# A change to a kernel

A Trainium2 kernel in Tile. Each change is traced through the code before it is run; then its result is given, and at the end why.

## The inputs

From the reference program:

~~~python
D_MODEL = 1024
BATCH = 1
SEQ = 1024
DEPTH = 1
DEC_BATCH = 8
DEC_SEQ = 4
PAST_LEN = 512
PAGE_SIZE = 128
MIX_WIDTH = D_MODEL
ATTN_WIDTH = MIX_WIDTH // 2
SSM_WIDTH = MIX_WIDTH - ATTN_WIDTH
HEAD_DIM = 64
N_HEADS = ATTN_WIDTH // HEAD_DIM
SSM_GROUP = 16
N_GROUPS = SSM_WIDTH // SSM_GROUP
STATE_DIM = 64
D_FF = 4 * D_MODEL
PLE_DIM = 256
Q_BLOCK = 128
IN_WIDTH = 3 * ATTN_WIDTH + N_HEADS + SSM_WIDTH
ALPHA = (2.0 * DEPTH) ** 0.25
BETA = (8.0 * DEPTH) ** -0.25
LN_EPS = 1e-5
FGATE_BIAS = 3.0
DT_MIN = 1e-3
DT_MAX = 1e-1
NEG_INF = -1e30
kernel_name = "fox_s5_parallel_heads_deepnorm_step"
~~~

The reference program's inputs, by name, type and shape:

~~~text
x_prompt: float32 [1, 1024, 1024]
x_sample: float32 [8, 4, 1024]
cache_k: float32 [1, 40, 128, 8, 64]
cache_v: float32 [1, 40, 128, 8, 64]
cache_logf: float32 [1, 40, 128, 8]
state_re: float32 [1, 8, 32, 64]
state_im: float32 [1, 8, 32, 64]
page_table: int32 [8, 4]
p_prompt: float32 [1, 1, 1024, 256]
p_sample: float32 [1, 8, 4, 256]
ln_in_g: float32 [1024]
ln_in_b: float32 [1024]
w_in: float32 [1, 1024, 2056]
b_f: float32 [1, 8]
lam_re: float32 [1, 32, 64]
lam_im: float32 [1, 32, 64]
log_dt: float32 [1, 32]
b_re: float32 [1, 32, 64, 16]
b_im: float32 [1, 32, 64, 16]
c_re: float32 [1, 32, 16, 64]
c_im: float32 [1, 32, 16, 64]
d_skip: float32 [1, 32, 16]
w_glu: float32 [1, 512, 512]
b_glu: float32 [1, 512]
w_out: float32 [1, 1024, 1024]
ln1_g: float32 [1, 1024]
ln1_b: float32 [1, 1024]
w_up: float32 [1, 1024, 4096]
w_down: float32 [1, 4096, 1024]
w_pe: float32 [1, 256, 1024]
w_pg: float32 [1, 1024, 1024]
b_pg: float32 [1, 1024]
ln2_g: float32 [1, 1024]
ln2_b: float32 [1, 1024]
~~~

## The kernel

This version passes the check below. Parts that the changes do not touch are left out, as marked.

~~~python
from contextlib import ExitStack
import numpy as np
import concourse.bass as bass
import concourse.tile as tile
from concourse import mybir
F32 = mybir.dt.float32
F32R = mybir.dt.float32r
I32 = mybir.dt.int32
U32 = mybir.dt.uint32
AF = mybir.ActivationFunctionType
ALU = mybir.AluOpType
AX = mybir.AxisListType
PSUM = bass.MemoryType.PSUM
DRAM = bass.MemoryType.DRAM
D = 1024
T = 1024
NS = 32
NT = T + NS
KD = D // 128
CH = NT // 3
HN = NT // 2
PC = NT // 4
H = 8
HD = 64
AW = 512
L = 8
NC = T // L
CB = NC + 8
NG = 32
GH = 16
FF = 4096
ALPHA = float(2.0 ** 0.25)
EPS = 1e-5
NEG = -1e30
TWO_PI = 6.283185307179586
MAGIC = 12582912.0
# ... lines 37 to 60 left out
def fox_s5_step(tc, a, o):
    nc = tc.nc
    V, S, G, PE, SY = nc.vector, nc.scalar, nc.gpsimd, nc.tensor, nc.sync
    ctx = ExitStack()
    def pool(name, bufs=1, stack=ctx, side="left", space=None):
        if space is DRAM:
            return stack.enter_context(tc.tile_pool(name=name, bufs=bufs, space=space))
        kw = {} if space is None else {"space": space}
        return stack.enter_context(tc.tile_pool(name=name, bufs=bufs, side=side, reuse_waits="tile", **kw))
    def tt(e, out, x, y, op):
        e.tensor_tensor(out, x, y, op=op)
    def ts(e, out, x, s1, op0, s2=None, op1=None):
        if op1 is None:
            e.tensor_scalar(out, x, s1, None, op0=op0)
        else:
            e.tensor_scalar(out, x, s1, s2, op0=op0, op1=op1)
    def stt(out, x, s, y, op0, op1):
        V.scalar_tensor_tensor(out=out, in0=x, scalar=s, in1=y, op0=op0, op1=op1)
    def f(x):
        return x.bitcast(F32)
    MUL, ADD, SUB, MAX, MIN = ALU.mult, ALU.add, ALU.subtract, ALU.max, ALU.min
# ... lines 82 to 85 left out
    def psum(name, **bufs):
        if cur:
            cur["ctx"].close()
        cur["ctx"] = ExitStack()
        cur["pool"] = pool(name, stack=cur["ctx"], space=PSUM)
        cur["bufs"] = bufs
    def bank2(name, tag="w"):
        return cur["pool"].tile([128, 2, 512], F32, tag=tag, name=name, bufs=cur["bufs"][tag])
    def bank(name="x", tag="b"):
        return cur["pool"].tile([128, 512], F32, tag=tag, name=name, bufs=cur["bufs"][tag])
    psum("psA", w=2, f=4)
    cst = cp.tile([128, OM], F32, name="cst")
    ident = cst[:, IDENT:IDENT + 128]
    hd = dp.tile([NT, D], F32, name="hd")
    qd = dp.tile([2, AW, NT], F32, name="qd")
    kkd = dp.tile([2, AW, NT], F32, name="kkd")
    vd = dp.tile([NT, AW], F32, name="vd")
    mixd = dp.tile([D, NT], F32, name="mixd")
    ud = dp.tile([4, 128, L * CB], F32, name="ud")
    yd = dp.tile([4, 128, L * CB], F32, name="yd")
    kd = dp.tile([NG, GH, 128], F32, name="kd")
    rld = dp.tile([H, T], F32, name="rld")
    cad = dp.tile([H, 8, T], F32, name="cad")
    pfd = dp.tile([8, H, 512], F32, name="pfd")
    lfd = dp.tile([8, H, 4], F32, name="lfd")
    pcd = dp.tile([64, 512], F32, name="pcd")
    w_in = a["w_in"][0]
    tiles = [(i * 128, 128) for i in range(8)] + [(T, NS)]
    mh = cp.tile([128, 1], F32, name="mh")
    V.memset(mh, -0.5)
    def tok_rows(prompt, sample, t0, r):
        return prompt[t0:t0 + r] if t0 < T else sample
    x_p, x_s = a["x_prompt"][0], a["x_sample"].rearrange("b t d -> (b t) d")
    def col128(vec, n, name, p=cp):
        t = p.tile([128, n], F32, name=name)
        SY.dma_start(out=t, in_=vec.rearrange("(k p) -> p k", p=128))
        return t
    def bcast(vec, name, p):
        t = p.tile([128, D], F32, name=name)
        SY.dma_start(out=t, in_=vec.rearrange("(o d) -> o d", o=1).broadcast_to([128, D]))
        return t
    def split(x, hi, lo, e=V):
        S.copy(hi, x)
        tt(e, lo, x, f(hi), SUB)
    def fold(out, ps, p):
        x = p.tile([NS, 512], F32, tag="fold", name="fold", bufs=1)
        S.copy(x, ps[32:64])
        tt(V, out, x, ps[0:32], ADD)
    def newest(engine):
        return [i for i in nc.cur_bb.bb.instructions if i.engine == engine][-1]
    def load_w(ap, nk=8):
        raw = wp.tile([128, nk, 128], F32, tag="raw", name="raw", bufs=2)
        SY.dma_start(out=raw, in_=ap.rearrange("(k p) c -> p k c", p=128))
        hi = wp.tile([128, nk, 128], F32R, tag="whi", name="whi", bufs=2)
        lo = wp.tile([128, nk, 128], F32R, tag="wlo", name="wlo", bufs=2)
        S.copy(hi, raw)
        tt(V, lo, raw, f(hi), SUB)
        return hi, lo
    def mm3(outs, w, x, nk):
        whi, wlo = w
        xhi, xlo = x
        for out, c0, n in outs:
            for k in range(nk):
                for i, (wt, xt) in enumerate(((whi, xhi), (whi, xlo), (wlo, xhi))):
                    PE.matmul(out, lhsT=wt[:, k], rhs=xt[:, k, c0:c0 + n],
                              start=(k == 0 and i == 0), stop=(k == nk - 1 and i == 2))
    def dense(w, x, nk, n=CH, last=CH):
        p2, p1 = bank2("mm2"), bank("mm1")
        mm3([(p2[:, 0, :n], 0, n), (p2[:, 1, :n], n, n), (p1[:, :last], 2 * n, last)], w, x, nk)
        return p2[:, :, :n], p1[:, :last]
    def ln_norm(p, halves, r):
        st = p.tile([128, 2, 6], F32, tag="lnst", name="st", bufs=3)
        for j, x in enumerate(halves):
            V.bn_stats(out=st[:r, j, :], in_=x)
        mv = p.tile([128, 2], F32, tag="lnmv", name="mv", bufs=3)
        V.bn_aggr(out=mv[:r], in_=st[:r])
        rs = p.tile([128, 1], F32, tag="lnrs", name="rs", bufs=3)
        ts(V, rs[:r], mv[:r, 1:2], EPS, ADD)
        tt(G, rs[:r], rs[:r], mh[:r], ALU.pow)
        nb = p.tile([128, 1], F32, tag="lnnb", name="nb", bufs=3)
        stt(nb[:r], mv[:r, 0:1], -1.0, rs[:r], MUL, MUL)
        return nb, rs
    hctx = ExitStack()
    hp = pool("hT", stack=hctx)
    hhi = hp.tile([128, KD, NT], F32R, name="hhi")
    hlo = hp.tile([128, KD, NT], F32R, name="hlo")
    with ExitStack() as st0:
        lp = pool("ln0", stack=st0, side="right")
        def load_x(i):
            t0, r = tiles[i]
            xt = lp.tile([128, D], F32, tag="x", name="xt", bufs=4)
            SY.dma_start(out=xt[:r], in_=tok_rows(x_p, x_s, t0, r))
            return xt
        hts = []
        def prep(i):
            xt = xts[i] if i < len(xts) else load_x(i)
            r = tiles[i][1]
            nb, rs = ln_norm(lp, [xt[:r, :512], xt[:r, 512:]], r)
            ht = lp.tile([128, D], F32, tag="h", name="ht", bufs=3)
            S.activation(out=ht[:r], in_=xt[:r], func=AF.Identity, scale=rs[:r], bias=nb[:r])
            tt(V, ht[:r], ht[:r], g_b[:r], MUL)
            hr = lp.tile([128, D], F32, tag="hr", name="hr", bufs=4)
            tt(G if i else V, hr[:r], ht[:r], b_b[:r], ADD)
            hts.append(hr)
# ... lines 190 to 193 left out
        zero = lp.tile([128, 512], F32R, name="zero")
        G.memset(f(zero), 0.0)
        for _ in range(22):
            PE.matmul(bank("warm", "f"), lhsT=zero[:, 0:128], rhs=zero, start=True, stop=True)
        acts, loads_ = [], []
        wvh = lp.tile([128, KD, AW], F32R, name="wvh")
        wvl = lp.tile([128, KD, AW], F32R, name="wvl")
        prep(0)
        for k in range(0, KD, 2):
            raw = lp.tile([128, 2, AW], F32, tag="rawv", name="rawv", bufs=4)
            SY.dma_start(out=raw, in_=w_in[k * 128:(k + 2) * 128, 2 * AW:3 * AW].rearrange("(k p) c -> p k c", p=128))
            split(raw, wvh[:, k:k + 2], wvl[:, k:k + 2])
            xts.append(load_x(len(xts)))
        for i, (t0, r) in enumerate(tiles):
# ... lines 208 to 218 left out
            if thin:
                xx = lp.tile([128, KD, 2 * NS], F32R, name="xx")
# ... lines 221 to 234 left out
            vs = lp.tile([128, AW], F32, tag="v", name="vs", bufs=2)
# ... lines 236 to 255 left out
    with ExitStack() as st1:
# ... lines 257 to 259 left out
        def bc(x, shape, *axes):
            for ax in axes:
                x = x.unsqueeze(ax)
            return x.broadcast_to(shape)
        def small(name):
            return sc.tile([128, NG], F32, name=name)
        def flip(name="xps"):
            return bank(name, "f")
        lamt = sc.tile([64, 2, 64], F32, name="lamt")
# ... lines 269 to 273 left out
        lam = sc.tile([128, 2, NG], F32, name="lam")
# ... lines 275 to 278 left out
        def exp_acc(x, name):
            n, r, q = small(name + "n"), small(name + "r"), small(name + "q")
            ni = sc.tile([128, NG], I32, name=name + "i")
# ... lines 282 to 300 left out
        def wrap(x, name):
            n, r = small(name + "n"), small(name + "r")
            ts(V, n, x, 1.0 / TWO_PI, MUL, MAGIC, ADD)
            ts(V, n, n, MAGIC, SUB)
            stt(r, n, -C1, x, MUL, ADD)
            stt(r, n, -C2, r, MUL, ADD)
            stt(r, n, -C3, r, MUL, ADD)
            ts(V, r, r, 3.1415925, MIN, -3.1415925, MAX)
            return r
        hpi = sc.tile([128, 1], F32, name="hpi")
# ... lines 311 to 321 left out
        pr = sc.tile([128, 9, NG], F32, name="pr")
        pi = sc.tile([128, 9, NG], F32, name="pi")
# ... lines 324 to 327 left out
        ta = sc.tile([128, 4, NG], F32, name="ta")
# ... lines 329 to 353 left out
        bbr, bbi = (sc.tile(sh, F32, name=n) for n in ("bbr", "bbi"))
        bri = ep.tile([128, 2, NG, GH], F32, tag="e", name="bri")
        bre, bim = bri[:, 0], bri[:, 1]
        tc1 = ep.tile(sh, F32, tag="kt", name="tc1", bufs=1)
# ... lines 358 to 366 left out
        p1, p2 = (sc.tile([128, 9, NG], F32, name=n) for n in ("p1", "p2"))
        q1, q2 = (sc.tile([128, L, NG], F32, name=n) for n in ("q1", "q2"))
# ... lines 369 to 378 left out
        crr, cii = (sc.tile([128, NG, GH], F32, name=n) for n in ("crr", "cii"))
        for dst, nm in ((crr, "c_re"), (cii, "c_im")):
            ct = ep.tile([128, 4, 2, HD], F32, tag="e", name="ct")
# ... lines 382 to 387 left out
        h0 = sc.tile([128, 8, NG], F32, name="h0")
        h0w = sc.tile([128, 8, NG], F32, name="h0w")
        for dst, order in ((h0, ("state_re", "state_im")), (h0w, ("state_im", "state_re"))):
            t = ep.tile([128, 2, 2, HD], F32, tag="e", name="h0t")
# ... lines 392 to 397 left out
        fs = sc.tile([128, 8, NG], F32, name="fs")
        a4 = sc.tile([128, 2, NG], F32, name="a4")
# ... lines 400 to 406 left out
        hlast = sc.tile([128, NG], F32, name="hlast")
# ... lines 408 to 414 left out
        fr, fh, fl_ = (sc.tile([128, 16], F32, name=n) for n in ("fr", "fh_", "fl_"))
        fhr = sc.tile([128, 16], F32R, name="fhr")
        m8p = sc.tile([128, 16], F32, name="m8p")
# ... lines 418 to 426 left out
        def tables(m):
            tcos = sp.tile(sh, F32, tag="tcos", name="tcos")
            tsin = sp.tile(sh, F32, tag="tsin", name="tsin")
            q = slice(4 * m, 4 * m + 4)
            t1, t2 = (sp.tile(sh, F32, tag=n, name=n) for n in ("ra", "rb"))
            tt(V, t1, bc(fh[:, q], sh, 2), bc(iota, sh, 1), MUL)
            tt(V, t2, bc(fl_[:, q], sh, 2), bc(iota, sh, 1), MUL)
            n = sp.tile(sh, F32, tag="rc", name="rn")
# ... lines 435 to 444 left out
        dsk = sc.tile([128, 8], F32, name="dsk")
# ... lines 446 to 449 left out
        def operators(m):
            gs = slice(8 * m, 8 * m + 8)
            def outer(x, y, n):
                xb = x[:, gs].unsqueeze(2).broadcast_to([128, 8, n, GH])
                yb = y[:, :, gs].rearrange("p j g -> p g j").unsqueeze(3).broadcast_to([128, 8, n, GH])
                return xb, yb
            pt_ = sp.tile([128, 8, 9, GH], F32, tag="pts", name="pts", bufs=2)
            tmp = sp.tile([128, 8, 9, GH], F32, tag="cat", name="cat", bufs=1)
# ... lines 458 to 461 left out
            ab = sp.tile([128, 8, L, GH], F32, tag="ab", name="ab", bufs=1)
            abt = sp.tile([128, 8, L, GH], F32, tag="cat", name="abt", bufs=1)
# ... lines 464 to 466 left out
            q_ = sp.tile([128, 8, 128], F32, tag="qt", name="qt", bufs=2)
# ... lines 468 to 473 left out
            bs = sp.tile([128, 8, 32], F32, tag="bs", name="bs")
# ... lines 475 to 484 left out
            ks = sp.tile([128, 2, 128], F32, tag="ks", name="ks", bufs=1)
# ... lines 486 to 491 left out
            tp = sp.tile([128, 8, 128], F32, tag="toep", name="toep", bufs=2)
# ... lines 493 to 497 left out
        def chunks(w):
            for c in range(3):
                ps = bank("mmc", ptag[0])[:, :CH]
                mm3([(ps, c * CH, CH)], w, (hhi, hlo), KD)
                yield c, ps
        u_t = {}
        def project_u(m):
            with ExitStack() as st:
                if m < 2:
                    st.enter_context(tc.issue_after(loads_[2 + m]))
                    st.enter_context(tc.issue_after(acts[5 + m]))
                w = load_w(w_in[:, 3 * AW + H + 128 * m:3 * AW + H + 128 * (m + 1)])
            us = sp.tile([128, L, CB], F32, tag="us", name="us", bufs=1)
            G.memset(us[:, 0:4, NC:CB], 0.0)
# ... lines 512 to 519 left out
            ut = sp.tile([128, 8, CB], F32, tag="ut", name="ut", bufs=2)
# ... lines 521 to 524 left out
        def mixer(m):
            ut, q_, pt_, tp = u_t.pop(m), qt.pop(m), pts.pop(m), toep.pop(m)
            q4 = slice(4 * m, 4 * m + 4)
            xs = sp.tile([128, 4, 2, CB], F32, tag="xs", name="xs")
# ... lines 529 to 540 left out
            xa, xb, ra, rb = (sp.tile(sh, F32, tag=n, name=n) for n in ("xa", "xb", "ra", "rb"))
# ... lines 542 to 547 left out
            rm = sp.tile(sh, F32, tag="rc", name="rm")
# ... lines 549 to 555 left out
            hs = sp.tile([128, 4, 2, NC + 1], F32, tag="hs", name="hs")
            G.memset(hs[:, :, :, 0:1], 0.0)
            ha, hb = (sp.tile(sh, F32, tag=n, name=n) for n in ("ra", "rb"))
            ra, rb = (sp.tile(sh, F32, tag=n, name=n) for n in ("rc", "rd"))
# ... lines 560 to 571 left out
            yg = sp.tile([128, 8, CB], F32, tag="us", name="yg")
# ... lines 573 to 591 left out
        idx = sc.tile([32, 1], I32, name="idx")
        SY.dma_start(out=idx, in_=pt32)
        pf = ep.tile([32, 128, H], F32, tag="e", name="pf")
# ... lines 595 to 597 left out
        pfh = ep.tile([32, H, 128], F32, tag="e", name="pfh")
# ... lines 599 to 601 left out
        c2 = ep.tile([64, 2, 512], F32, tag="e", name="c2")
        SY.dma_start(out=c2[:, 0], in_=pfd.rearrange("b h t -> (b h) t"))
        G.memset(c2[:, 1], 1.0)
        pc = ep.tile([64, 512], F32, tag="e", name="pc")
# ... lines 606 to 611 left out
        rawf = sp.tile([128, KD, H], F32, tag="ra", name="rawf")
        SY.dma_start(out=rawf, in_=w_in[:, 3 * AW:3 * AW + H].rearrange("(k p) c -> p k c", p=128))
        wf = sp.tile([128, KD, 40], F32R, tag="xs", name="wf")
        G.memset(f(wf), 0.0)
        G.tensor_copy(wf[:, :, 0:8], rawf)
        tt(V, wf[:, :, 32:40], rawf, f(wf[:, :, 0:8]), SUB)
        bf = sc.tile([8, 1], F32, name="bf")
        SY.dma_start(out=bf, in_=a["b_f"].rearrange("o h -> h o"))
        fx = ep.tile([8, 3, CH], F32, tag="e", name="fx")
# ... lines 621 to 632 left out
        A, B, C, Dd = (sp.tile([128, 72], F32, tag=t, name=n) for n, t in
# ... lines 634 to 649 left out
        lf = ep.tile([8, NT], F32, tag="e", name="lf")
# ... lines 651 to 661 left out
        one = sp.tile([8, T], F32, tag="qt", name="one", bufs=2)
        G.memset(one, 1.0)
        c_ = ep.tile([8, T], F32, tag="e", name="csum")
        V.tensor_tensor_scan(out=c_, data0=one, data1=lf[:, 0:T], initial=0.0, op0=MUL, op1=ADD)
        cx = ep.tile([128, T], F32R, tag="e", name="cx")
# ... lines 667 to 673 left out
        ks_t = cp.tile([128, 4, NS], F32, name="kst")
        qs_t = cp.tile([128, 4, NS], F32, name="qst")
        def project_k(m):
            w = load_w(w_in[:, AW + 128 * m:AW + 128 * (m + 1)])
            ke = ep.tile([128, NT], F32, tag="e", name="ke")
            for c, ps in chunks(w):
                cs_ = slice(c * CH, (c + 1) * CH)
                kh = ep.tile([128, CH], F32R, tag="eh", name="kh")
                kl = ep.tile([128, CH], F32R, tag="el", name="kl")
# ... lines 683 to 689 left out
            for u in range(3):
                p2_ = flip()
                if u < 2:
                    kt = ep.tile([128, 4, 128], F32, tag="kt", name="kt", bufs=1)
# ... lines 694 to 700 left out
                else:
                    kt = ep.tile([NS, 128], F32, tag="kts", name="kts", bufs=1)
                    S.copy(kt, p2_[0:NS, 0:128])
                    SY.dma_start(out=a["o_ks"][:, cs_], in_=kt)
        def project_q(m):
            w = load_w(w_in[:, 128 * m:128 * (m + 1)])
            for c, ps in chunks(w):
                cs_ = slice(c * CH, (c + 1) * CH)
                qh = ep.tile([128, CH], F32R, tag="eh", name="qh")
                ql = ep.tile([128, CH], F32R, tag="el", name="ql")
                S.mul(qh, ps, -0.125)
                stt(ql, ps, -0.125, f(qh), MUL, SUB)
                SY.dma_start(out=qd[0, 128 * m:128 * m + 128, cs_], in_=f(qh))
                SY.dma_start(out=qd[1, 128 * m:128 * m + 128, cs_], in_=f(ql))
            tt(G, qs_t[:, m], f(qh[:, CH - NS:CH]), f(ql[:, CH - NS:CH]), ADD)
        def last_states():
            so = ep.tile([128, 4, 128], F32, tag="kt", name="so", bufs=1)
            ps = flip()
            for u in range(2):
                PE.transpose(ps[:, u * 128:u * 128 + 128], fs[:, 4 * u:4 * u + 4].rearrange("p b g -> p (b g)"), ident)
            PE.transpose(ps[0:NG, 256:384], hlast, ident)
            S.copy(so[:, 0:2].rearrange("p u c -> p (u c)"), ps[:, 0:256])
            S.copy(so[0:NG, 2], ps[0:NG, 256:384])
            for ri, nm in enumerate(("re", "im")):
                cs_ = slice(ri * 64, ri * 64 + 64)
                G.dma_start(out=a["o_s%ss" % nm].rearrange("(u b) g p -> (b g) u p", u=2), in_=so[:, 0:2, cs_])
                G.dma_start(out=a["o_s%sp" % nm], in_=so[0:NG, 2, cs_])
        for m in range(4):
            mixer(m)
            if m < 3:
                operators(m + 1)
            if m < 3:
                project_k(m)
                project_q(m)
            else:
                project_k(3)
                last_states()
                project_q(3)
    psum("psB", s=3, t=2, o=1, f=2)
    ptag[0] = "f"
    qctx, actx, h1bctx, h1ctx, smctx, gctx = (ExitStack() for _ in range(6))
    h1x = pool("h1x", stack=h1ctx, side="right")
    aq_ = pool("attq", 2, stack=qctx, side="right")
    gp = pool("glu", stack=gctx, side="right")
    def slot(j, d=F32R):
        return (h1x, h1b)[j // 2].tile([128, 2 * L * CB], d, tag=f"u{j}", name="u", bufs=1)
    msk = aq_.tile([128, 512], F32, name="msk", bufs=1)
    G.memset(msk[:, 0:384], 0.0)
    G.tensor_copy(msk[:, 384:512], cst[:, TRI:TRI + 128])
    ins_, vs_, rows = {}, {}, {}
    def loads(h):
        hs_ = slice(h * 64, h * 64 + 64)
        qa = aq_.tile([128, T], F32R, tag="qa", name="qa")
        qb = aq_.tile([68, T], F32R, tag="qb", name="qb")
        ka = aq_.tile([128, T], F32R, tag="ka", name="ka")
        kb = aq_.tile([68, T], F32R, tag="kb", name="kb")
        for j in range(2):
            SY.dma_start(out=f(qa[j * 64:j * 64 + 64]), in_=qd[0, hs_, 0:T])
            SY.dma_start(out=f(ka[j * 64:j * 64 + 64]), in_=kkd[j, hs_, 0:T])
        SY.dma_start(out=f(qb[0:64]), in_=qd[1, hs_, 0:T])
        SY.dma_start(out=f(kb[0:64]), in_=kkd[0, hs_, 0:T])
        SY.dma_start(out=f(qb[64:68]), in_=cad[h, 0:4])
        SY.dma_start(out=f(kb[64:68]), in_=cad[h, 4:8])
        ins_[h] = qa, qb, ka, kb
    def vload(h):
        vs_[h] = ap_.tile([128, 8, HD], F32, tag="vr", name="vr")
        SY.dma_start(out=vs_[h], in_=vd[0:T].rearrange("(i p) c -> p i c", p=128)[:, :, h * 64:h * 64 + 64])
    def weights(h):
        qa, qb, ka, kb = ins_.pop(h)
        nm = ap_.tile([128, 8], F32, tag="nm", name="nm")
        for i in range(8):
            W = 128 * (i + 1)
            nb, n = (1, W) if W <= 512 else (2, W // 2)
            qs_ = slice(i * 128, i * 128 + 128)
            ss = []
            if nb == 2:
                nm1 = ap_.tile([128, 1], F32, tag="nm1", name="nm1")
            for c in range(nb):
                ps = bank("ss", "s")[:, 0:n]
                for x, y, kk in ((qb, kb, 68), (qa, ka, 128)):
                    PE.matmul(ps, lhsT=x[0:kk, qs_], rhs=y[0:kk, c * n:(c + 1) * n],
                              start=(kk == 68), stop=(kk == 128))
                ss.append(ps)
                if c < nb - 1:
                    V.tensor_reduce(out=nm1, in_=ps, axis=AX.X, op=MIN)
                else:
                    V.tensor_tensor_reduce(out=ps, in0=ps, in1=msk[:, 512 - n:512], scale=1.0,
                                           scalar=nm1 if c else -3.0 * NEG, op0=ADD, op1=MIN, accum_out=nm[:, i:i + 1])
            pr_ = ap_.tile([128, 512 * nb], F32, tag=f"row{nb}", name="row", bufs=4)
            for c, ps in enumerate(ss):
                S.activation(out=pr_[:, c * n:(c + 1) * n], in_=ps, func=AF.Exp, scale=-1.0, bias=nm[:, i:i + 1],
                             accum_out=lsum[:, h, i + 4 * c:i + 4 * c + 1])
            rows[h, i] = pr_
            yield
    def values(h):
        hs_ = slice(h * 64, h * 64 + 64)
        vr = vs_.pop(h)
        vv = ap_.tile([128, 8, 2, HD], F32R, tag="vv", name="vv")
        V.tensor_copy(vv[:, :, 0], vr)
        tt(G, vv[:, :, 1], vr, f(vv[:, :, 0]), SUB)
        for u in range(2):
            po = bank("po", "o")
            for j in range(4 * u + 4):
                i0 = max(j, 4 * u)
                n = 512 * (u + 1) - 128 * i0
                t = bank("tw", "t")[:, 0:n]
                for i in range(i0, 4 * u + 4):
                    PE.transpose(t[:, (i - i0) * 128:(i - i0) * 128 + 128], rows[h, i][:, j * 128:j * 128 + 128], ident)
                ph = ap_.tile([128, 512], F32R, tag="ph", name="ph", bufs=3)[:, 0:n]
                pl = ap_.tile([128, 512], F32R, tag="pl", name="pl", bufs=3)[:, 0:n]
                pe = ap_.tile([128, 512], F32, tag="pe", name="pe", bufs=4)[:, 0:n]
                S.copy(pe, t)
                V.tensor_copy(ph, pe)
                tt(G, pl, pe, f(ph), SUB)
                o = po[:, 512 - n:512]
                v = vv[:, j].rearrange("p a d -> p (a d)")
                PE.matmul(o, lhsT=v, rhs=ph, start=(j == 0), stop=False, skip_group_check=True)
                PE.matmul(o, lhsT=v, rhs=pl, start=False, stop=(j == 4 * u + 3), skip_group_check=True)
                yield
            ol = ap_.tile([64, 512], F32, tag="ol", name="ol", bufs=1)
            S.copy(ol, po[64:128])
            oh = ap_.tile([64, 512], F32, tag="oh", name="oh", bufs=2)
            tt(V, oh, po[0:64], ol, ADD)
            SY.dma_start(out=mixd[hs_, u * 512:u * 512 + 512], in_=oh)
    bg, bgt = [], [0.0, 0.0]
    def fill(t):
        bgt[1] += t
        while bg and bgt[0] < bgt[1]:
            x = next(bg[0], None)
            if x is None:
                bg.pop(0)
            else:
                bgt[0] += x
    def sample(bp):
        def page():
            t = bp.tile([128, AW], F32, tag="pg", name="pg", bufs=6)
            i, z = todo.pop(0)
            if z == "cache_k":
                pvs[i] = SY.value_load(idr[0:1, i:i + 1], min_val=0, max_val=a["cache_k"].shape[1] - 1)
            pv = pvs[i] if z == "cache_k" else pvs.pop(i)
            SY.dma_start(out=t, in_=a[z][0][bass.DynSlice(pv, 1)].rearrange("n t h d -> (n t) (h d)"))
            pages.append(t)
        st = slot(0, F32)
        qbd = st[:, 0:1024].rearrange("p (b k c) -> p b k c", b=8, k=4)
        om_c, vsm = st[:, 1024:1536], st[0:NS, 1536:2048]
        SY.dma_start(out=om_c, in_=a["consts"][:, OM:END])
        SY.dma_start(out=vsm, in_=vd[T:NT])
        idr = bp.tile([1, 32], I32, name="idr", bufs=1)
        SY.dma_start(out=idr, in_=pt32.rearrange("n w -> w n"))
        st = slot(1, F32)
        cc, nc_ = st[0:64, 0:516], st[0:64, 516:1032]
        p, pT = st[:, 1032:1548], st[:, 1548:2060].rearrange("p (g c) -> p g c", g=4)
        SY.dma_start(out=cc[:, 0:512], in_=pcd)
        l4 = bp.tile([64, 2, 4], F32, name="l4", bufs=1)
        SY.dma_start(out=l4[:, 0], in_=lfd.rearrange("b h t -> (b h) t"))
        G.memset(l4[:, 1], 1.0)
        V.tensor_tensor_scan(out=cc[:, 512:516], data0=l4[:, 1], data1=l4[:, 0], initial=0.0, op0=MUL, op1=ADD)
        ts(V, cc[:, 512:516], cc[:, 512:516], cc[:, 511:512], ADD)
        ts(V, nc_, cc, -1.0, MUL)
        G.memset(qbd, 0.0)
        for h in range(H):
            e = slice((h % 2) * 64, (h % 2) * 64 + 64)
            ts(G, qbd[e, :, h // 2, 4 * h:4 * h + 4], qs_t[e, h // 2].rearrange("p (b t) -> p b t", t=4), -1.0, MUL, 1.0, MUL)
        oT = bp.tile([128, 4, NS], F32, name="oT", bufs=1)
        pages, pvs = [], {}
        todo = [(16 * half + b4 * 4 + g, z) for half in range(2) for z in ("cache_k", "cache_v")
                for g in range(4) for b4 in range(4)]
        for _ in range(6 - 1):
            page()
        yield 0.0
        for half in range(2):
            sel = cst[0:64, SEL + half * 128:SEL + half * 128 + 128]
            ps = bank("ssm", "f")
            PE.matmul(ps, lhsT=sel, rhs=nc_[:, 0:512], start=True, stop=False, skip_group_check=True)
            for g in range(4):
                kT = slot(2 + g % 2, F32)[:, 0:2048].rearrange("p (a b c) -> p a b c", a=4, b=4)
                for b4 in range(4):
                    kp = pages.pop(0)
                    if todo:
                        page()
                    t = bank("tk", "f").rearrange("p (k c) -> p k c", k=4)
                    for hp_ in range(4):
                        PE.transpose(t[:, hp_], kp[:, hp_ * 128:hp_ * 128 + 128], ident)
                    if b4 % 2:
                        V.tensor_copy(kT[:, b4], t)
                    else:
                        S.copy(kT[:, b4], t)
                    yield 0.45
                for hp_ in range(4):
                    for b4 in reversed(range(4)):
                        PE.matmul(ps[b4 * 32:b4 * 32 + 32, g * 128:g * 128 + 128], lhsT=qbd[:, half * 4 + b4, hp_],
                                  rhs=kT[:, b4, hp_], start=False, stop=(g == 3 and hp_ == 3),
                                  tile_position=(0, b4 * 32), skip_group_check=True)
                yield 0.95
            pn = bank("ssn", "f")[:, 0:8]
            PE.matmul(pn[:, 4:8], lhsT=sel, rhs=cc[:, 512:516], start=True, stop=False, skip_group_check=True)
            PE.matmul(pn[:, 0:4], lhsT=sel, rhs=nc_[:, 512:516], start=False, stop=False, skip_group_check=True)
            for b4 in range(4):
                rows = slice(b4 * 32, b4 * 32 + 32)
                b = half * 4 + b4
                for hp_ in range(4):
                    last = hp_ == 3 and b4 == 3
                    PE.matmul(pn[rows, 0:4], lhsT=qbd[:, b, hp_], rhs=ks_t[:, hp_, 4 * b:4 * b + 4], start=False,
                              stop=last, tile_position=(0, b4 * 32), skip_group_check=True)
            yield 0.9
            cq = bp.tile([128, 4], F32, tag="cq", name="cq")
            tt(V, cq, pn[:, 4:8], cst[:, QM:QM + 4], MUL)
            cq1 = bp.tile([128, 1], F32, tag="cq1", name="cq1")
            V.tensor_reduce(out=cq1, in_=cq, axis=AX.X, op=ADD)
            ts(V, p[:, 0:512], ps, cq1, ADD)
            stt(p[:, 512:516], pn[:, 0:4], cq1, cst[:, NM:NM + 4], ADD, ADD)
            nm = bp.tile([128, 1], F32, tag="nm", name="nm")
            V.tensor_reduce(out=nm, in_=p, axis=AX.X, op=MAX, negate=True)
            ll = bp.tile([128, 1], F32, tag="ll", name="ll")
            S.activation(out=p, in_=p, func=AF.Exp, bias=nm, accum_out=ll)
            V.reciprocal(ll, ll)
            ts(V, p, p, ll, MUL)
            yield 0.0
            t = bank("tpp", "f")
            for g in range(4):
                PE.transpose(t[:, g * 128:g * 128 + 128], p[:, g * 128:g * 128 + 128], ident)
            S.copy(pT.rearrange("p g c -> p (g c)"), t)
            pe = bp.tile([128, 8, 4], F32, tag="pe", name="pe")
            tt(V, pe, p[:, 512:516].unsqueeze(1).broadcast_to([128, 8, 4]),
               cst[:, BLK + half * 32:BLK + half * 32 + 32].rearrange("p (b t) -> p b t", t=4), MUL)
            t = bank("tpe", "f")
            PE.transpose(t[0:32, 0:128], pe.rearrange("p b t -> p (b t)"), ident)
            pnT = bp.tile([32, 128], F32, tag="pnT", name="pnT")
            S.copy(pnT, t[0:32, 0:128])
            yield 0.6
            po = bank("po", "f")
            for g in range(5):
                vps = [pages.pop(0) for b4 in range(4)] if g < 4 else [vsm] * 4
                for b4 in reversed(range(4)):
                    rows = slice(b4 * 32, b4 * 32 + 32)
                    PE.matmul(po[rows], lhsT=pT[:, g, rows] if g < 4 else pnT[:, rows], rhs=vps[b4],
                              start=(g == 0), stop=(g == 4), tile_position=(0, b4 * 32), skip_group_check=True)
                for _ in range(4):
                    if todo:
                        page()
                yield 1.9
            om = bp.tile([128, AW], F32, tag="om", name="om", bufs=1)
            tt(V, om, po, om_c, MUL)
            t = bank("tpo", "f")
            for hp_ in range(4):
                PE.matmul(t[:, hp_ * 16:hp_ * 16 + 16], lhsT=om[:, hp_ * 128:hp_ * 128 + 128],
                          rhs=cst[:, OS:OS + 16], start=(hp_ == 0), stop=(hp_ == 3), skip_group_check=True)
            yield 0.3
            S.copy(oT[:, :, half * 16:half * 16 + 16], t[:, 0:64].rearrange("p (k c) -> p k c", k=4))
        SY.dma_start(out=mixd[0:AW, T:NT].rearrange("(k p) c -> p k c", p=128), in_=oT)
    NB = L * CB
    ys = []
    for n in range(2):
        gp.tile([128, NB], F32, tag="sg", name="sg", bufs=2)
    gp.tile([128, NT], F32, tag="mo", name="mo")
    def load_y(m):
        t = gp.tile([128, NB], F32, tag="yf", name="yf", bufs=4)
        if m < 3:
            SY.dma_start(out=t, in_=yd[m])
        else:
            for g in range(8):
                SY.dma_start(out=t[g * 16:g * 16 + 16].rearrange("p (l c) -> p l c", l=L),
                             in_=yd[m].rearrange("(l h) (g c) -> g h l c", l=L, g=8)[g])
        ys.append(t)
    def glu():
        def load_g(m):
            raw, hi, lo = (wp.tile([128, 4, 256], d, tag=t, name=t, bufs=2)
                           for t, d in (("raw", F32), ("whi", F32R), ("wlo", F32R)))
            SY.dma_start(out=raw, in_=a["w_glu"][0][:, 256 * m:256 * m + 256].rearrange("(k p) c -> p k c", p=128))
            split(raw, hi, lo, V)
            return hi, lo
        w = [load_g(0), load_g(1)]
        yield 0.0
        y = []
        for m in range(4):
            if m % 2 == 0:
                sl = [slot(m + j).rearrange("p (m n) -> p m n", m=2) for j in range(2)]
            y.append([x[:, m % 2] for x in sl])
            split(ys[m], *y[m])
            yield 0.0
        for m in range(4):
            hi, lo = (x[:, :, m % 2 * 128:m % 2 * 128 + 128] for x in w[m // 2])
            sg = gp.tile([128, NB], F32, tag="sg", name="sg", bufs=2)
            yf = ys[m]
            cuts = ((0, 364), (364, 364), (728, 360))
            pgs = [bank("mmg", t) for t in "ffo"] if m == 0 else [None] * 3
            for k in range(4 if m == 0 else 0):
                for (c0, n), ps in zip(cuts, pgs):
                    for i, (wt, xt) in enumerate(((hi, 0), (hi, 1), (lo, 0))):
                        PE.matmul(ps[:, :n], lhsT=wt[:, k], rhs=y[k][xt][:, c0:c0 + n], start=(k == 0 and i == 0), stop=(k == 3 and i == 2))
                yield 1.39
            for (c0, n), ps in zip(cuts, pgs):
                if m:
                    ps = bank("mmg", "f")
                    for k in range(4):
                        for i, (wt, xt) in enumerate(((hi, 0), (hi, 1), (lo, 0))):
                            PE.matmul(ps[:, :n], lhsT=wt[:, k], rhs=y[k][xt][:, c0:c0 + n], start=(k == 0 and i == 0), stop=(k == 3 and i == 2))
                S.activation(out=sg[:, c0:c0 + n], in_=ps[:, :n], func=AF.Tanh, scale=0.5, bias=bglu[:, m:m + 1])
                yield 1.85 if m else 0.0
            ts(V, sg, sg, 0.5, MUL, 0.5, ADD)
            mo = gp.tile([128, NT], F32, tag="mo", name="mo")
            yv = yf.rearrange("p (l c) -> p c l", l=L)
            sv = sg.rearrange("p (l c) -> p c l", l=L)
            tt(V, mo[:, 0:T].rearrange("p (c l) -> p c l", l=L), yv[:, 0:NC], sv[:, 0:NC], MUL)
            tt(V, mo[:, T:NT].rearrange("p (b t) -> p b t", t=4), yv[:, NC:CB, 4:8], sv[:, NC:CB, 4:8], MUL)
            SY.dma_start(out=mixd[AW + 128 * m:AW + 128 * m + 128], in_=mo)
        gctx.close()
    ahead = (x for h in range(H) for x in weights(h))
    def steps(n):
        for _ in range(n):
            next(ahead, None)
    for m in range(4):
        load_y(m)
    loads(0)
    hctx.close()
    h1b = pool("h1b", stack=h1bctx)
    bp = pool("smp", 2, stack=smctx)
    ap_ = pool("att", 2, stack=actx)
    bg += [glu(), sample(bp)]
    lsum = ap_.tile([128, H, 12], F32, name="lsum", bufs=1)
    fill(1e-3)
    vload(0)
    for i in range(4):
        steps(1)
        fill(5)
        if i == 1:
            loads(1)
    for h in range(H - 1):
        for j, _ in enumerate(values(h)):
            if j < 4 or j % 2:
                steps(1)
            fill(.35 if h < 4 else .6)
            if j == 2:
                vload(h + 1)
            if j == 3 and h + 2 < H:
                loads(h + 2)
    vals = values(H - 1)
    for j in range(4):
        next(vals)
        steps(1)
        fill(.6)
    steps(1)
    qctx.close()
    h1p = pool("h1", stack=h1ctx, side="right")
    woctx = ExitStack()
    woa = pool("woa", stack=woctx, side="right")
    wo = {}
    def load_wo(k, p, q, e=V):
        hi, lo = (p.tile([128, D], F32R, name=f"wo{n}{k}") for n in "hl")
        raw = q.tile([128, D], F32, tag="raw" if q is wp else "z", name="rawo", bufs=2 if q is wp else 3)
        SY.dma_start(out=raw, in_=a["w_out"][0][k * 128:(k + 1) * 128])
        split(raw, hi, lo, e)
        wo[k] = hi, lo
    for k in range(4, 8):
        load_wo(k, woa, wp, V)
    mixv = mixd.rearrange("(k p) t -> p k t", p=128)
    dv = "p (c n) -> p c n"
    mxs, pss, order = {}, {}, [0, 1, 2, 3, 4, 5, 8, 6, 7]
    def load_mx(i):
        mx = wp.tile([128, KD, 128], F32, tag="raw", name="mx", bufs=2)
        t0, r = tiles[i]
        SY.dma_start(out=mx[:, 4:8, :r], in_=mixv[:, 4:8, t0:t0 + r])
        return mx, [wp.tile([128, KD, 128], F32R, tag=t, name=t, bufs=2) for t in ("whi", "wlo")]
    def half(i, k0):
        t0, r = tiles[i]
        if k0:
            mxs[i] = load_mx(i)
            pss[i] = [bank("pso", t) for t in ("ss", "so")[order.index(i) % 2]]
        mx, (mh_, ml_) = mxs[i]
        ks_ = slice(k0, k0 + 4)
        S.copy(mh_[:, ks_, :r], mx[:, ks_, :r])
        lo = mh_[:, ks_, r:2 * r] if t0 == T else ml_[:, ks_, :r]
        tt(V, lo, mx[:, ks_, :r], f(mh_[:, ks_, :r]), SUB)
        for k in range(k0, k0 + 4):
            for c, ps in enumerate(pss[i]):
                cs_ = slice(c * 512, (c + 1) * 512)
                for j, (x, w) in enumerate(((mh_, wo[k][0]), (mh_, wo[k][1]), (ml_, wo[k][0]))):
                    if t0 == T:
                        if j < 2:
                            n = 2 * r - r * j
                            PE.matmul(ps[:n], lhsT=x[:, k, :n], rhs=w[:, cs_], start=(k == 4 and j == 0), stop=(k == 3),
                                      skip_group_check=True)
                        continue
                    PE.matmul(ps[:r], lhsT=x[:, k, :r], rhs=w[:, cs_], start=(k == 4 and j == 0), stop=(k == 3 and j == 2))
            yield
    rbs = {}
    def load_rb(i, rb=None):
        t0, r = tiles[i]
        if t0 < T:
            rb = wop.tile([128, 4, 128], F32, tag="rb", name="rb", bufs=2) if rb is None else rb
            rbs[i] = rb
            for j in range(2):
                SY.dma_start(out=rb[j * 64:j * 64 + 64, :, :r],
                             in_=rld.rearrange("(k j) t -> j k t", j=2)[j:j + 1, :, t0:t0 + r].broadcast_to([64, 4, r]))
    def load_at(i):
        t0, r = tiles[i]
        mx = mxs[i][0]
        SY.dma_start(out=mx[:, 0:4, :r], in_=mixv[:, 0:4, t0:t0 + r])
        if t0 < T:
            rb = rbs.pop(i)
            tt(V, mx[:, 0:4, :r], mx[:, 0:4, :r], rb[:, :, :r], MUL)
    rl = ap_.tile([128, H, 8], F32, name="rl", bufs=1)
    tt(V, lsum[:, :, 4:8], lsum[:, :, 4:8], lsum[:, :, 8:12], ADD)
    V.reciprocal(rl, lsum[:, :, 0:8])
    t = bank("trl", "t")[0:64, 0:128]
    PE.transpose(t, rl.rearrange("p h i -> p (h i)"), ident)
    rlt = ap_.tile([64, 128], F32, name="rlt", bufs=1)
    S.copy(rlt, t)
    SY.dma_start(out=rld.rearrange("h (i c) -> (h i) c", c=128), in_=rlt)
    for i in range(2):
        load_rb(i, ap_.tile([128, 512], F32, tag="row1", name="rb", bufs=4).rearrange("p (k n) -> p k n", k=4))
    ssm = (x for i in range(2) for x in half(i, 4))
    for j, _ in enumerate(vals):
        if j % 2:
            next(ssm, None)
        fill(.3)
    actx.close()
    op = pool("out", 2, stack=smctx)
    wop = pool("wob", stack=woctx, side="right")
    for k in range(4):
        load_wo(k, wop, op, V)
        next(ssm, None)
        fill(.5)
    for _ in ssm:
        fill(.5)
    for i in range(2):
        load_at(i)
    ub = {(kh, 0): [h1p.tile([128, 4, HN], F32R, name=f"u{n}{kh}") for n in "hl"] for kh in range(2)}
    pend = []
    def gate(w, th, tag):
        pss = []
        for c in range(2):
            ps = bank("mmg", tag)[:, 0:PC]
            for k in range(KD):
                xh, xl = (x[:, k % 4, c * PC:(c + 1) * PC] for x in ub[k // 4, th])
                for n, (wt, xt) in enumerate(((w[0], xh), (w[0], xl), (w[1], xh))):
                    PE.matmul(ps, lhsT=wt[:, k], rhs=xt, start=(k == 0 and n == 0), stop=(k == KD - 1 and n == 2))
            pss.append(ps)
        return pss
    def finish():
        z, t0, r = pend.pop(0)
        u_ = op.tile([128, KD, 128], F32, tag="u", name="u", bufs=1)
        for c in range(2):
            pt_ = bank("psh", "t").rearrange("p (k c) -> p k c", k=4)
            for k in range(4):
                PE.transpose(pt_[:, k, :r], z[:r, (4 * c + k) * 128:(4 * c + k + 1) * 128], ident[:r, :r])
            for k in range(4):
                j = 4 * c + k
                if k % 2 and n >= 7:
                    ts(V, u_[:, j, :r], pt_[:, k, :r], g1[:, j:j + 1], MUL, b1[:, j:j + 1], ADD)
                else:
                    S.activation(out=u_[:, j, :r], in_=pt_[:, k, :r], func=AF.Identity,
                                 scale=g1[:, j:j + 1], bias=b1[:, j:j + 1])
        for kh in range(2):
            for th, lo, hi in ((0, t0, min(t0 + r, HN)), (1, max(t0, HN), t0 + r)):
# ... lines 1156 to 1160 left out
    for n, i in enumerate(order):
        t0, r = tiles[i]
        ht = op.tile([128, D], F32, tag="ht", name="ht")
        SY.dma_start(out=ht[:r], in_=hd[t0:t0 + r])
        if 0 < n < 8:
            x = order[n + 1]
            for _ in half(x, 4):
                fill(.5)
            load_rb(x)
            load_at(x)
        for _ in half(i, 0):
            fill(.5)
        if i == 3:
            fill(1e9)
            ub.update({(kh, 1): [slot(2 - 2 * kh + j)[:, 0:4 * HN].rearrange("p (k n) -> p k n", k=4) for j in range(2)]
                       for kh in range(2)})
        z = op.tile([128, D], F32, tag="z", name="z", bufs=3)
# ... lines 1178 to 1195 left out
    accd = [dp.tile([128, NT], F32, name=f"accd{i}") for i in range(KD)]
    gd = [dp.tile([128, 7 if i < FF // 512 - 1 else 4, 2, HN], F32, name=f"gd{i}") for i in range(FF // 512)]
    tctx = ExitStack()
    tp_ = pool("comb", stack=tctx, side="right")
    tb = {j: [tp_.tile([128, 4, HN], F32R, name=f"t{n}{j}") for n in "hl"] for j in (3, 0, 1, 2)}
    with ExitStack() as st1:
        pp = pool("gate", stack=st1)
        def load_we(m):
            raw, hi, lo = (pp.tile([128, 2, 128], d, tag=n, name=n, bufs=2) for n, d in (("wer", F32), ("weh", F32R), ("wel", F32R)))
            SY.dma_start(out=raw, in_=a["w_pe"][0][:, 128 * m:128 * m + 128].rearrange("(k p) c -> p k c", p=128))
            split(raw, hi, lo)
            return hi, lo
        pet = [pp.tile([128, 2, NT], F32R, name=f"pet{n}") for n in "hl"]
        def embed():
            praw = [wp.tile([128, 4, 256], F32, tag="raw", name="praw", bufs=2) for j in range(2)]
            ps_ = pp.tile([NS, 256], F32, name="ps_")
# ... lines 1212 to 1222 left out
        for m in range(8):
            w = load_w(a["w_pg"][0][:, 128 * m:128 * m + 128]) if m > 1 else wg[m]
            if m < 4:
                x, y = [pp.tile([128, 2, HN], F32, tag=f"x{j}", name="x") for j in range(2)]
            sg = pp.tile([128, NT], F32, tag="sg", name="sgp", bufs=2)
# ... lines 1228 to 1238 left out
            h1 = pp.tile([128, 2, HN], F32, tag="h1", name="h1t", bufs=1)
# ... lines 1240 to 1258 left out
    def sums(p, x11, x12, x21, x22, n):
        s1, s2, s3, s4 = (p.tile([128, 4 if p is up_ else n, 128], F32, tag=f"s{j}", name="s")[:, 0:n] for j in range(4))
        tt(G, s1, x21, x22, ADD)
        tt(G, s2, s1, x11, SUB)
        tt(G, s3, x11, x21, SUB)
        tt(G, s4, x12, s2, SUB)
        return s1, s2, s3, s4
    def ring(p, x, n, bufs, e=V):
        x_ = p.tile([128, 2, 4 if p is up_ else n, 128], F32R, tag="a", name="a", bufs=bufs)[:, :, 0:n]
        split(x, x_[:, 0], x_[:, 1], e)
        return x_[:, 0], x_[:, 1]
    def wraw():
        return (wp.tile([128, 8, 128], d, tag=t, name=t, bufs=2)
                for t, d in (("raw", F32), ("whi", F32R), ("wlo", F32R)))
    def product(ps, w, x, n, start):
        for k in range(n):
            for j, (wt, xt) in enumerate(((w[0], x[0]), (w[0], x[1]), (w[1], x[0]))):
                for p in range(2):
                    PE.matmul(ps[:, p, :PC], lhsT=wt[:, k], rhs=xt[:, k, p * PC:(p + 1) * PC],
                              start=(start and k == 0 and j == 0), stop=(k == n - 1 and j == 2), skip_group_check=True)
    psum("psU", a=1, c=1, b=2)
    xs_ = (ub[0, 0], tb[1], ub[1, 0], tb[0], tb[2], ub[1, 1], tb[3])
    NP_ = FF // 256
    NG_ = NP_ // 2
# ... lines 1283 to 1285 left out
    def xslot():
        n = (6, 7, 0, 1, 8, 9, 2, 3, 10, 11, 4, 5)[gn[0] % 12]
        gn[0] += 1
        return dn.tile([128, 2, 2, HN], F32R, tag=f"x{n}", name="x")
    def put(gr, c):
        xx = xslot()
        SY.dma_start(out=f(xx[:, 1]), in_=gd[gr][:, c])
        yield
        S.copy(xx[:, 0], f(xx[:, 1]))
        tt(V, xx[:, 1], f(xx[:, 1]), f(xx[:, 0]), SUB)
        yield xx[:, 0], xx[:, 1]
    PO = (P1, P2, P3, P5, P7, P6, P4)
    def q(x, fh, dh):
        return x.rearrange("p (f k h) c -> p f k h c", f=2, k=2)[:, fh, :, dh]
    def dload(gr, m, w=None):
        raw, hi, lo = w or wraw()
        for j, z in enumerate((2 * gr, 2 * gr + NP_)):
            for dh in range(2):
                d0 = (4 * dh + m) * 128
                SY.dma_start(out=q(raw, j, dh),
                             in_=a["w_down"][0][z * 128:z * 128 + 256, d0:d0 + 128].rearrange("(k p) c -> p k c", p=128))
        return raw, hi, lo
    def accload(m):
        for u in range(2):
            SY.dma_start(out=pacc[m][:, P2 + 2 * u:P4 + 2 * u], in_=accd[m + 4 * u].rearrange("p (a n) -> p a n", a=2))
    def dsums(p, w, bufs, ss=None):
        raw, hi, lo = w
        if ss is None:
            ss = sums(p, q(raw, 0, 0), q(raw, 1, 0), q(raw, 0, 1), q(raw, 1, 1), 2)
        s4, s1, s3, s2 = (ring(p, ss[j], 2, bufs, G) for j in (3, 0, 2, 1))
        x11, x12, x22 = ((q(hi, fh, dh), q(lo, fh, dh)) for fh, dh in ((0, 0), (1, 0), (1, 1)))
        return (P1, x11), (P2, x12), (P3, s4), (P5, s1), (P7, s3), (P6, s2), (P4, x22)
    with ExitStack() as st1:
        up_ = pool("up", stack=st1)
        up_.tile([128, 4, HN], F32, tag="e4", name="e4")
        for _ in range(2):
            up_.tile([128, KD, 128], F32, tag="raw", name="raw1", bufs=2)
        for n in ("p1", "p5", "u2", "v"):
            up_.tile([128, HN], F32, tag=n, name=n)
        for j in range(4):
            up_.tile([128, 4, 128], F32, tag=f"s{j}", name="s")
        for _ in range(5):
            up_.tile([128, 2, 4, 128], F32R, tag="a", name="a", bufs=5)
        for i in range(NP_):
            r0, hi, lo = wraw()
            p1, p5, u2, v = (up_.tile([128, HN], F32, tag=n, name=n) for n in ("p1", "p5", "u2", "v"))
            c4, e4 = (up_.tile([128, 4, HN], F32, tag=n, name=n) for n in ("c4", "e4"))
            r1 = up_.tile([128, KD, 128], F32, tag="raw", name="raw1", bufs=2)
# ... lines 1334 to 1344 left out
            def pv_(x):
                return x.rearrange("p (a n) -> p a n", a=2)
# ... lines 1347 to 1396 left out
            pacc[0] = dn.tile([128, 4 * L * CB], F32, name="pacc0")[:, 0:8 * HN].rearrange("p (j n) -> p j n", j=8)
            for n in range(12):
                dn.tile([128, 2, 2, HN], F32R, tag=f"x{n}", name="x")
# ... lines 1400 to 1425 left out
    pacc.update({m: pap.tile([128, 8, HN], F32, name=f"pacc{m}") for m in (1, 2, 3)})
    acc = [pacc[m % 4][:, P2 + m // 4 * 2:P4 + m // 4 * 2].rearrange("p a n -> p (a n)") for m in range(KD)]
    def combine(m):
        x = pacc[m]
        for n, (o, z) in enumerate(((P6, P1), (P2, P1), (P3, P5), (P7, P6), (P3, P6), (P4, P7), (P8, P5), (P8, P7))):
            tt((V, G, G, V, V, V, G, G)[n], x[:, o], x[:, o], x[:, z], ADD)
    def combine_dma(m, step):
        x = pacc[m]
        for o, z in (((P6, P1), (P2, P1), (P3, P5), (P8, P5)), ((P7, P6), (P3, P6)), ((P4, P7), (P8, P7)))[step]:
            G.dma_start(out=x[:, o], in_=x[:, z], accum_op=ADD)
# ... lines 1436 to 1488 left out
        raw, hi, lo = dload(NG_ - 1, m, w) if m else wn
# ... lines 1490 to 1492 left out
    with ExitStack() as st1:
# ... lines 1494 to 1499 left out
        for c0, c1, ts_ in ((792, NT, (7, 8)), (HN, 792, (5, 6)), (256, HN, (2, 3, 4)), (0, 256, (0, 1))):
            th = c0 // HN
            pst = [bank2("psf") for i in ts_]
            st = [lp.tile([128, 2, 6], F32, tag=f"st{n}", name="st") for n in range(len(ts_))]
            def transposes(k):
                for i, ps, x in zip(ts_, pst, st):
                    t0, r = tiles[i]
                    PE.transpose(ps[:r, k // 4, (k % 4) * 128:(k % 4) * 128 + 128], acc[k][:, t0:t0 + r], ident)
                    if k % 4 == 3:
                        V.bn_stats(out=x[:r, k // 4, :], in_=ps[:r, k // 4])
# ... lines 1510 to 1533 left out
            for i, x in zip(ts_, st):
                r = tiles[i][1]
                mv, rs, nb = (lp.tile([128, n], F32, tag=f"{t}{i % 3}", name=t) for t, n in (("mv", 2), ("rs", 1), ("nb", 1)))
# ... lines 1537 to 1556 left out
                    def affine(z=z, o=o, r=r):
                        for h in range(2):
                            d = slice(512 * h, 512 * h + 512)
                            tt(V, z[:r, d], z[:r, d], g_b[:r, d], MUL)
                            tt(G, z[:r, d], z[:r, d], b_b[:r, d], ADD)
                        SY.dma_start(out=o, in_=z[:r])
# ... lines 1563 to 1580 left out
_INS = ["x_prompt", "x_sample", "cache_k", "cache_v", "cache_logf", "state_re", "state_im", "page_table",
# ... lines 1582 to 1584 left out
_OUTS = [("o_yp", (T, D), (1, T, D)), ("o_ys", (NS, D), (8, 4, D)),
         ("o_kp", (T, AW), (1, 1, T, H, HD)), ("o_vp", (T, AW), (1, 1, T, H, HD)), ("o_fp", (T, H), (1, 1, T, H)),
         ("o_srep", (NG, HD), (1, 1, NG, HD)), ("o_simp", (NG, HD), (1, 1, NG, HD)),
         ("o_ks", (NS, AW), (1, 8, 4, H, HD)), ("o_vs", (NS, AW), (1, 8, 4, H, HD)), ("o_fs", (NS, H), (1, 8, 4, H)),
         ("o_sres", (8, NG, HD), (1, 8, NG, HD)), ("o_sims", (8, NG, HD), (1, 8, NG, HD))]
def kernel(**inputs):
# ... lines 1591 to 1594 left out
    for name in _INS + ["consts"]:
# ... lines 1596 to 1599 left out
        a[name] = nc.dram_tensor(f"in_{name}_dram", x.shape, mybir.dt.from_np(x.dtype), kind="ExternalInput").ap()
    for name, shape, _ in _OUTS:
        a[name] = nc.dram_tensor(f"out_{name}_dram", shape, F32, kind="ExternalOutput").ap()
# ... lines 1603 to 1607 left out
~~~

## The check

Each version is built for the chip and then run in the instruction-level simulator with its race detector on. The run must end, and the outputs must be finite and agree with the reference within bounds. A version can fail by a data race, a semaphore race, a deadlock, NaN or inf, wrong values, a read of memory that it has not written, or a refusal by the build. The simulator fills memory that was never written with NaN and refuses most reads of bytes that still belong to an earlier tile. Tile gives a tile its slot at its first write; tiles of one tag take their slots in the order in which the code first writes them, while other ready work may be reordered; a deadlock over slots is found when the kernel is built.

## Change 1, to the kernel above

~~~diff
--- before.py
+++ after.py
@@ -831,9 +831,10 @@
                 bg.pop(0)
             else:
                 bgt[0] += x
+    NPG = 7
     def sample(bp):
         def page():
-            t = bp.tile([128, AW], F32, tag="pg", name="pg", bufs=6)
+            t = bp.tile([128, AW], F32, tag="pg", name="pg", bufs=NPG)
             i, z = todo.pop(0)
             if z == "cache_k":
                 pvs[i] = SY.value_load(idr[0:1, i:i + 1], min_val=0, max_val=a["cache_k"].shape[1] - 1)
@@ -865,7 +866,7 @@
         pages, pvs = [], {}
         todo = [(16 * half + b4 * 4 + g, z) for half in range(2) for z in ("cache_k", "cache_v")
                 for g in range(4) for b4 in range(4)]
-        for _ in range(6 - 1):
+        for _ in range(NPG - 1):
             page()
         yield 0.0
         for half in range(2):
@@ -939,7 +940,7 @@
                     if todo:
                         page()
                 yield 1.9
-            om = bp.tile([128, AW], F32, tag="om", name="om", bufs=1)
+            om = bp.tile([128, AW], F32, tag="pg", name="om", bufs=NPG)
             tt(V, om, po, om_c, MUL)
             t = bank("tpo", "f")
             for hp_ in range(4):
@@ -1029,7 +1030,7 @@
         for j, _ in enumerate(values(h)):
             if j < 4 or j % 2:
                 steps(1)
-            fill(.35 if h < 4 else .6)
+            fill(.5 if h < 4 else .7)
             if j == 2:
                 vload(h + 1)
             if j == 3 and h + 2 < H:
@@ -1038,7 +1039,7 @@
     for j in range(4):
         next(vals)
         steps(1)
-        fill(.6)
+        fill(.7)
     steps(1)
     qctx.close()
     h1p = pool("h1", stack=h1ctx, side="right")
~~~

### Trace

1. The diff by hunk.
 - `NPG = 7` is a Python constant, and tag "pg" of pool `bp` goes from 6 to 7 slots of [128, 512] F32.
 - The prefetch becomes `range(NPG - 1)`, so 6 page loads instead of 5.
 - `om` leaves its own one-slot tag "om" and joins tag "pg"; shape and dtype match.
 - `fill(.35 ... .6)` becomes `fill(.5 ... .7)` in the head loop.
 - `fill(.6)` becomes `fill(.7)` in the last head's loop.

2. Space. A "pg" slot is 512 * 4 = 2048 bytes per partition. One is added, and the 2048 bytes of tag "om" go away. The net is 0 bytes, so the pool does not grow.

3. Names and operands. `NPG` is set in the enclosing function before `sample(bp)` runs. `tt(V, om, po, om_c, MUL)` has one PSUM input (`po`) and one SBUF input (`om_c`), which the Trainium skill's PSUM page allows for VectorE. `om` is fully written before the `tpo` matmuls read it. No fault in operands.

4. K loop, half 0. `todo` has 2 * 2 * 16 = 64 entries. The prefetch takes 6. Each trip does `kp = pages.pop(0)` and then `page()`, which leaves 6 listed plus `kp`, or 7 tiles for 7 slots. The first trip writes tile 7 into the free slot. The second trip's tile 8 needs tile 1's slot, which is released by tile 1's transposes, issued earlier and not needing tile 8. After 16 trips 22 tiles have been requested and 16 consumed. The K loop closes.

5. V loop, half 0. For g = 0, `pages.pop(0)` four times leaves 2 listed, the matmuls use the four, and four `page()` calls restore 6. After g = 3, 38 are requested and 32 consumed. At g = 4, `vps` is `[vsm] * 4`, so nothing is popped, yet `for _ in range(4): if todo: page()` still runs. 64 - 38 = 26 entries remain, so four more pages are requested: 42 requested, 32 consumed, 10 outstanding. All ten are half 1 `cache_k` pages, tiles 33 to 42.

6. Does this overshoot already break the passing code? There it is 5 + 32 + 4 - 32 = 9 outstanding for 6 slots. The three late loads only wait; `om` has its own slot, so the half 0 tail runs, half 1's transposes follow and free the pages. That resolves the count.

7. Where does `om` stand now? It is the 43rd tile of tag "pg" in first-write order, behind tiles 33 to 42. Seven slots hold 33 to 39 once half 0's pages are released. Tile 40 needs 33 released, 41 needs 34, 42 needs 35, and `om` needs 36. Tile 36 is `kp` at half 1, g = 0, b4 = 3. Its last readers are `PE.transpose(t[:, hp_], kp[...], ident)` into `bank("tk", "f")`.

8. Can those transposes run before `om` is written? PSUM tag "f" has `f=2`. `po = bank("po", "f")` holds one slot until its last reader, `tt(V, om, po, om_c, MUL)`. The next "f" tile is `tpo`, first written by matmuls with `lhsT=om[...]`. Half 1's `ssm` and every `tk` come after `tpo` in that tag's first-write order. So `tk` waits for `tpo`, `tpo` waits for `om`, `om` waits for tile 36's release, and that waits for `tk`.

9. Might reordering of ready work open the cycle? Suppose `ssm` could pass `tpo`: it would take the second "f" slot and keep it until `ts(V, p[:, 0:512], ps, cq1, ADD)`, after all of half 1's K pages. The first slot stays with `po`, whose release needs `om`. No slot is left for `tk`, and even the first release, of tile 33, cannot happen. Neither the DMA queue nor an idle engine changes this.

10. Half 1 tail, for completeness: 42 requests plus 16 in the K loop is 58, and the remaining 6 run out during the V loop. At that `om` no page is outstanding, so the second trip would close. Only half 0 is at fault.

11. The fill hunks. Larger values only advance `bg` faster. The glu's use of the "o" bank at m = 0 costs 4 * 1.39 = 5.56 and falls within the unchanged early `fill(5)` calls. `gctx.close()` still precedes `qctx.close()`: the two early fills plus later ones exceed glu's 22.2 in total. No fault there, and no larger fill removes the page count of step 5, which is fixed by `sample` itself.

12. Weighing. The cycle of steps 7 and 8 holds on every schedule and arises in slot allocation, so it should be met when the kernel is built, before any value is computed. Nothing else found competes with it. The forecast is a deadlock over the "pg" slots and the "f" banks.

Verdict before the run: it deadlocks (chance of passing: 3 in 100).

### Result

The version deadlocked.

~~~text
DeadlockException: Deadlock detected!
Tile pg_4879 (needed by I-4889, InstDMACopy from kernel.py::842) is waiting for a slot of tag 'pg' (without tag= or offset=, a tile's tag is its name) of pool 'smp' (bufs=7); all of that tag's slots are held by pg_4651, pg_4662, pg_4755, pg_4766, pg_4777, pg_4788, pg_4868.
Tile ht_7138 (needed by I-7139, InstDMACopy from kernel.py::1165) is waiting for a slot of tag 'ht' (without tag= or offset=, a tile's tag is its name) of pool 'out' (bufs=2); all of that tag's slots are held by ht_6936, ht_7036.
Tile u_6701 (needed by I-6934, InstTensorCopy from kernel.py::1160) is waiting for a slot of tag 'u0' of pool 'h1x' (bufs=1); all of that tag's slots are held by u_3538.
Tile u_7013 (needed by I-7019, InstActivation from kernel.py::1153) is waiting for a slot of tag 'u' (without tag= or offset=, a tile's tag is its name) of pool 'out' (bufs=1); all of that tag's slots are held by u_6909.
Tile pso_7042 (needed by I-7046, InstMatmult from kernel.py::1085) is waiting for a slot of tag 's' of pool 'psB' (bufs=3); all of that tag's slots are held by pso_6848, pso_6849, pso_6942.
Tile raw_7209 (needed by I-7210, InstDMACopy from kernel.py::138) is waiting for a slot of tag 'raw' (without tag= or offset=, a tile's tag is its name) of pool 'wts' (bufs=2); all of that tag's slots are held by mx_6844, raw_7203.
Tile whi_7205 (needed by I-7207, InstTensorCopy from kernel.py::141) is waiting for a slot of tag 'whi' (without tag= or offset=, a tile's tag is its name) of pool 'wts' (bufs=2); all of that tag's slots are held by whi_6846, whi_7040.
If the tiles on a line above must be live at the same time, raise bufs= for their tag or give some of them another tag.
  line 1604, in kernel: with tile.TileContext(nc, schedule_with_timeline_sim=True) as tc:
~~~

## Trying a fix

Steps 5 and 7 found it. The first message line gives tag 'pg' of pool 'smp', bufs=7: pg_4879 is tile 40, and pg_4651 to pg_4868 are tiles 33 to 39. A repair must keep the g = 4 requests from preceding `om`.

~~~diff
--- before.py
+++ after.py
@@ -938,5 +938,5 @@
                               start=(g == 0), stop=(g == 4), tile_position=(0, b4 * 32), skip_group_check=True)
                 for _ in range(4):
-                    if todo:
+                    if todo and g < 4:
                         page()
                 yield 1.9
~~~

Half 0 now ends with 38 requests and 32 consumed, so six pages are held and `om` takes the seventh slot without needing half 1. Tile 40 then waits only for `om` or the oldest page. Half 1 starts V with six pages listed and requests all 64 by g = 2, leaving four for g = 3. Space is unchanged. The remaining risk is the new interleaving from the larger fills, which the first fault could hide. Chance of passing: 90 in 100.

The patched version passed the check.

The run confirms that the order of requests was the fault and that the changed fills pass with it mended, though not on a chip. The patch cures the fault. It gives up only the one early load that the seventh slot allowed at g = 4 of half 0. "A repair must keep the g = 4 requests from preceding `om`" is false: its old one-slot tag would also free `om` from them.

## Why change 1 failed

The check's text gives the deciding rule: a tile gets its slot at its first write, and tiles of one tag are first written in code order. A slot cannot be kept for `om` while earlier pages wait. Before the change `om` had a tag of its own, so pages requested beyond the ring merely waited. Moving the `bp.tile` call earlier would decide nothing, since the first write is still the `tt`.

On a chip. The build stops while the instructions are being ordered, so no program exists and nothing reaches a chip.

The trace in hindsight. The forecast was right, and steps 5, 7 and 8 decided it. The message fits step 7's "Seven slots hold 33 to 39", with tile 40 as the first waiter. It also bears out step 9's doubt about reordering, since tile 33 is never released.

Step 11 is false in "the two early fills": `for i in range(4):` makes four `fill(5)` calls, 20 in all. Glu's total of 5.56 + 9 * 1.85 = 22.21 still needs later fills, which the head loop supplies, so its conclusion stands. The patched version keeps the changed fill values and passed, which bears that out.

To carry over. When a tile joins the tag of a prefetched ring, count every request that precedes its first write, including trips that request without consuming. Then check that the slot it needs is released by work that does not itself wait for that tile.
